# A change to a kernel

A Trainium2 kernel in Tile. Each change is traced through the code before it is run; then its result is given, and at the end why.

## The inputs

From the reference program:

~~~python
D_MODEL = 1024
BATCH = 1
SEQ = 256
DEPTH = 2
N_MIXERS = 2
N_A_LAYERS = (DEPTH + 1) // 2
N_B_LAYERS = DEPTH // 2
D_FF = ((8 * D_MODEL // 3 + 127) // 128) * 128
CHUNK = 128
A_DIM = 2 * D_MODEL
A_HEADS = 8
A_HEAD_DIM = A_DIM // A_HEADS
POOL_WINDOWS = (2, 4, 8, 16)
B_GROUPS = len(POOL_WINDOWS)
B_DIM = D_MODEL
B_GROUP_DIM = B_DIM // B_GROUPS
EPS = 1e-6
kernel_name = "hybrid_sgu_pool_macaron"
_first_inputs = setup_inputs
_narrow_inputs = setup_inputs
_drawn_inputs = setup_inputs
def setup_inputs(seed: int = 0) -> dict:
    key = jax.random.key(seed)
    ks = jax.random.split(key, 16)
    f32 = jnp.float32
    nrm = lambda k, shape, fan_in: jax.random.normal(k, shape, f32) * (fan_in ** -0.5)
    gain = lambda k, shape: 1.0 + 0.02 * jax.random.normal(k, shape, f32)
    return {
        "x": jax.random.normal(ks[0], (BATCH, SEQ, D_MODEL), f32),
        "ffn_norm": gain(ks[1], (DEPTH, 2, D_MODEL)),
        "ffn_w_in": nrm(ks[2], (DEPTH, 2, D_MODEL, 2 * D_FF), D_MODEL),
        "ffn_w_out": nrm(ks[3], (DEPTH, 2, D_FF, D_MODEL), D_FF),
        "mix_norm": gain(ks[4], (DEPTH, D_MODEL)),
        "a_w_in": nrm(ks[5], (N_A_LAYERS, D_MODEL, 2 * A_DIM), D_MODEL),
        "a_v_norm": gain(ks[6], (N_A_LAYERS, A_DIM)),
        "a_w_s": nrm(ks[7], (N_A_LAYERS, A_HEADS, CHUNK, CHUNK), CHUNK),
        "a_b_s": 1.0 + 0.02 * jax.random.normal(ks[8], (N_A_LAYERS, A_HEADS, CHUNK), f32),
        "a_w_out": nrm(ks[9], (N_A_LAYERS, A_DIM, D_MODEL), A_DIM),
        "b_w_in": nrm(ks[10], (N_B_LAYERS, D_MODEL, B_DIM), D_MODEL),
        "b_w_grp": nrm(ks[11], (N_B_LAYERS, B_GROUPS, B_GROUP_DIM, B_GROUP_DIM), B_GROUP_DIM),
        "b_scale": gain(ks[12], (N_B_LAYERS, B_DIM)),
        "b_w_out": nrm(ks[13], (N_B_LAYERS, B_DIM, D_MODEL), B_DIM),
        "final_norm": gain(ks[14], (D_MODEL,)),
    }
def setup_inputs(seed=0):
    import zlib
    import numpy as np
    out = dict(_first_inputs(seed))
    spreads = {}
    factors = {'ffn_norm': 3.848,
     'mix_norm': 3.021,
     'a_v_norm': 7.393,
     'a_b_s': 5.636,
     'b_scale': 5.43,
     'final_norm': 2.873}
    for name, (base, spread) in spreads.items():
        noise = np.random.default_rng([zlib.crc32(name.encode()), seed]).standard_normal(out[name].shape)
        drawn = base * np.exp(spread * noise) if base else spread * noise
        out[name] = __import__('jax').numpy.asarray(drawn.astype(out[name].dtype))
    for name, factor in factors.items():
        out[name] = (out[name] * factor).astype(out[name].dtype)
    return out
def setup_inputs(seed=0):
    out = dict(_narrow_inputs(seed))
    wider = {'a_v_norm': 4.45, 'a_b_s': 4.11, 'b_scale': 5.43, 'final_norm': 3.24}
    for name, times in wider.items():
        mean = out[name].mean()
        out[name] = (mean + times * (out[name] - mean)).astype(out[name].dtype)
    return out
def setup_inputs(seed=0):
    import zlib
    import numpy as np
    out = dict(_drawn_inputs(seed))
    spreads = {}
    factors = {}
    for name, (base, spread) in spreads.items():
        noise = np.random.default_rng([zlib.crc32(name.encode()), seed]).standard_normal(out[name].shape)
        drawn = base * np.exp(spread * noise) if base else spread * noise
        out[name] = __import__('jax').numpy.asarray(drawn.astype(out[name].dtype))
    for name, factor in factors.items():
        out[name] = (out[name] * factor).astype(out[name].dtype)
    return out
~~~

## The kernel

This version passes the check below.

~~~python
import math
from contextlib import ExitStack
import numpy as np
import concourse.bass as bass
import concourse.tile as tile
from concourse import mybir
from concourse.masks import make_identity
from concourse._compat import with_exitstack
F32 = mybir.dt.float32
F32R = mybir.dt.float32r
AF = mybir.ActivationFunctionType
ALU = mybir.AluOpType
P = 128
D = 1024
S = 256
FF = 2816
DEPTH = 2
EPS = 1e-6
NT = S // P
KD = D // P
A_DIM = 2 * D
HEADS = 8
HD = A_DIM // HEADS
WINDOWS = (2, 4, 8, 16)
NG = len(WINDOWS)
GD = D // NG
NCH = FF // 256
NA = 2 * A_DIM // 512
FFN_R = (0.5, None)
GELU_C = math.sqrt(2.0 / math.pi)
MIX_R = ((math.sqrt(0.044715), GELU_C, 0.5), ())
RAW_BUFS = 4
W_BUFS = 8
LAG = 4
LAG_MIX = 2
LAG_END = 2
PACE = 3
LOW = 2
HOP = 3
GATE = 10
T2K = 8
BATCH = 2
TURN = 6
TURN_MIX = 3
WAY = 14
LEFT, RIGHT = (tuple((t, h) for t in range(NT)) for h in range(2))
@with_exitstack
def trunk_kernel(
    ctx: ExitStack,
    tc: tile.TileContext,
    x_in: bass.AP,
    ffn_norm0: bass.AP,
    ffn_norm: bass.AP,
    ffn_w_in: bass.AP,
    ffn_w_out: bass.AP,
    mix_norm: bass.AP,
    a_w_in: bass.AP,
    a_v_norm: bass.AP,
    a_ws: bass.AP,
    a_bs: bass.AP,
    a_w_out: bass.AP,
    b_w_in: bass.AP,
    b_w_grp: bass.AP,
    b_scale: bass.AP,
    b_w_out: bass.AP,
    final_norm: bass.AP,
    band: bass.AP,
    inv_cnt: bass.AP,
    out: bass.AP,
):
    nc = tc.nc
    V, A, G, PE = nc.vector, nc.scalar, nc.gpsimd, nc.tensor
    const = ctx.enter_context(tc.tile_pool(name="const", bufs=1))
    rawp = ctx.enter_context(tc.tile_pool(name="rawp", bufs=RAW_BUFS))
    wp = ctx.enter_context(tc.tile_pool(name="wp", bufs=W_BUFS))
    hp = ctx.enter_context(tc.tile_pool(name="hp", bufs=1))
    gp = ctx.enter_context(tc.tile_pool(name="gp", bufs=24))
    sq = ctx.enter_context(tc.tile_pool(name="sq", bufs=2))
    hbm = ctx.enter_context(tc.tile_pool(name="hbm", bufs=2, space=bass.MemoryType.DRAM))
    tmp = ctx.enter_context(tc.tile_pool(name="tmp", bufs=2))
    tiny = ctx.enter_context(tc.tile_pool(name="tiny", bufs=4))
    pm = ctx.enter_context(tc.tile_pool(name="pm", bufs=6, space=bass.MemoryType.PSUM))
    pt = ctx.enter_context(tc.tile_pool(name="pt", bufs=2, space=bass.MemoryType.PSUM))
    x = [const.tile([P, D], F32, name=f"x{t}") for t in range(NT)]
    ident = const.tile([P, P], F32, name="ident")
    neg_half = const.tile([P, 1], F32, name="neg_half")
    gcol = const.tile([P, KD], F32, name="gcol")
    fl = "p k t -> p (k t)"
    def f32(ap):
        return ap.bitcast(F32)
    def t2k(name):
        return tmp.tile([P, 512], F32, name=name, tag="t2k", bufs=T2K)
    def g_tile(name, cols=None):
        return gp.tile(cols or [P, 2, S], F32R, name=name, tag="g2k")
    pending = []
    state = {"in": False, "cool": 0, "hush": 0, "loaded": 0, "half": 0, "piece": 0, "taken": 0, "free": 0}
    def later(n, fn):
        pending.append([n, fn])
    def tick(flush=False):
        if state["in"]:
            return
        state["in"] = True
        for p in pending:
            p[0] -= 1
        state["cool"] -= 1
        state["hush"] -= 1
        while True:
            due = [p for p in pending if flush or p[0] <= 0]
            if not due:
                break
            pending.remove(due[0])
            due[0][1]()
        pump()
        state["in"] = False
    def mm3(acc, ah, al, bh, bl, start, stop):
        PE.matmul(acc, lhsT=ah, rhs=bh, start=start, stop=False)
        PE.matmul(acc, lhsT=ah, rhs=bl, start=False, stop=False)
        PE.matmul(acc, lhsT=al, rhs=bh, start=False, stop=stop)
        tick()
    halves = []
    def by_unit(units):
        halves.extend(u[:, e * 1024:(e + 1) * 1024] for u in units for e in range(2))
    def by_pair(chunks):
        by_unit([c[u] for u in range(2) for c in chunks[:2]])
        by_unit([u for c in chunks[2:] for u in c])
    def by_column(units, lag):
        cut = len(units) - lag
        by_unit(units[:cut])
        halves.extend(u[:, e * 1024:(e + 1) * 1024] for e in range(2) for u in units[cut:])
    for i in range(DEPTH):
        j = i // 2
        (by_pair if i else lambda cs: by_unit(sum(cs, [])))([[ffn_w_in[2 * i, c, u] for u in range(2)] for c in range(NCH)])
        by_column([ffn_w_out[2 * i, u] for u in range(NCH)], LAG)
        if i % 2 == 0:
            by_pair([[a_w_in[j, c, u] for u in range(2)] for c in range(NA)])
            by_column([a_w_out[j, u] for u in range(A_DIM // 256)], LAG_MIX)
        else:
            by_unit([b_w_in[j, 0, u] for u in range(2)] + [b_w_grp[j]])
            by_unit([b_w_in[j, 1, u] for u in range(2)])
            by_column([b_w_out[j, u] for u in range(4)], LAG_MIX)
        by_pair([[ffn_w_in[2 * i + 1, c, u] for u in range(2)] for c in range(NCH)])
        by_column([ffn_w_out[2 * i + 1, u] for u in range(NCH)], LAG if i + 1 < DEPTH else LAG_END)
    raws, ws_ = {}, {}
    n_halves = len(halves)
    def fetch(parts=1):
        n = state["loaded"]
        if n == n_halves:
            return
        state["loaded"] += 1
        raws[n] = rawp.tile([P, 1024], F32, name="raw", tag="raw")
        w = 1024 // parts
        for e in range(parts):
            nc.sync.dma_start(raws[n][:, e * w:(e + 1) * w], halves[n][:, e * w:(e + 1) * w])
    def pieces(n):
        return 2 if n < 4 else 1
    def split_piece(now=False):
        n, q = state["half"], state["piece"]
        if q == 0:
            ws_[n] = tuple(wp.tile([P, 1024], F32R, name=f"w{e}", tag=f"w{e}") for e in ("hi", "lo"))
        hi, lo = ws_[n]
        raw = raws[n]
        w = 1024 // pieces(n)
        c = slice(q * w, (q + 1) * w)
        A.copy(hi[:, c], raw[:, c])
        last = q + 1 == pieces(n)
        state["half"], state["piece"] = (n + 1, 0) if last else (n, q + 1)
        def low():
            V.tensor_tensor(lo[:, c], raw[:, c], f32(hi[:, c]), op=ALU.subtract)
            if last:
                fetch()
        lows.append((n, low))
        later(LOW, lambda: run_low(low))
        if now:
            run_low(low)
    lows = []
    def run_low(low):
        while any(f is low for _, f in lows):
            lows.pop(0)[1]()
    def ahead():
        return state["half"] < min(n_halves, state["free"] + W_BUFS)
    def pump():
        if state["cool"] <= 0 and state["hush"] <= 0 and ahead():
            split_piece()
            state["cool"] = PACE if state["half"] - state["taken"] > 2 else PACE - 1
    def take(whole=True):
        n = state["taken"]
        state["taken"] += 1
        while whole and state["half"] <= n:
            assert state["half"] < state["free"] + W_BUFS
            split_piece()
        while whole and lows and lows[0][0] <= n:
            lows.pop(0)[1]()
        return ws_[n]
    def release():
        def f():
            state["free"] += 1
        later(1, f)
    def load_gain(src):
        g = tmp.tile([P, D], F32, name="gain", tag="gain")
        nc.sync.dma_start(g, src.partition_broadcast(P))
        return g
    def rsqrt(ms, tag):
        o = tiny.tile([P, 1], F32, name=tag, tag=tag, bufs=2)
        G.tensor_tensor(o, ms, neg_half, op=ALU.pow)
        return o
    def scaled(a, b, name):
        o = tiny.tile([P, 1], F32, name=name, tag="scaled", bufs=12)
        V.tensor_scalar(o, a, b, None, op0=ALU.mult)
        return o
    def split(ps, hi, lo, gap=1):
        A.copy(hi, ps)
        low = lambda: V.tensor_tensor(lo, ps, f32(hi), op=ALU.subtract)
        if gap:
            later(gap, low)
        else:
            low()
    def square(t, c):
        sq = t2k("sq")
        a = tiny.tile([P, 1], F32, name="ssq", bufs=6)
        A.activation(sq[:, :c.stop - c.start], x[t][:, c], AF.Square, scale=1.0 / 32.0, accum_out=a)
        return a
    def rstd(t, parts):
        ms = tiny.tile([P, 1], F32, name="ms")
        V.tensor_scalar(ms, parts[0], parts[1], EPS, op0=ALU.add, op1=ALU.add)
        return rsqrt(ms, f"rstd{t}")
    def norm_T(gain, factors, across=(), back=TURN):
        hT = [[None, None, None, []] for _ in range(NT)]
        ssq = {0: [], 1: []}
        def tiles(t, h):
            if h == 0:
                for e, n in enumerate(("hh", "hl")):
                    hT[t][e] = hp.tile([P, KD * P], F32R, name=f"{n}{t}", tag=f"{n}{t}")
            return hT[t][:2]
        def stat(t, h):
            ssq[t].append(square(t, slice(h * 512, (h + 1) * 512)))
            if h == 1:
                later(1, lambda: rows(t))
        def rows(t):
            r = hT[t][2] = rstd(t, ssq[t])
            later(1, lambda: hT[t][3].extend(scaled(r, r if f is None else f, f"r{t}") for f in factors))
        def first(t, h):
            ps = pt.tile([P, 4, P], F32, name="tp", tag="tp")
            for e in range(4):
                k = 4 * h + e
                PE.transpose(ps[:, e, :], x[t][:, k * P:(k + 1) * P], ident)
            c = slice(h * 512, (h + 1) * 512)
            hh, hl = tiles(t, h)
            xs = t2k("xs")
            g = gcol[:, 4 * h:4 * h + 4].unsqueeze(2).to_broadcast([P, 4, P])
            V.tensor_tensor(xs.rearrange("p (k t) -> p k t", k=4), ps, g, op=ALU.mult)
            def fin():
                A.copy(hh[:, c], xs)
                V.tensor_tensor(hl[:, c], xs, f32(hh[:, c]), op=ALU.subtract)
            return fin
        def half(t, h):
            c = slice(h * 512, (h + 1) * 512)
            xs = t2k("xs")
            V.tensor_tensor(xs, x[t][:, c], gain[0][:, c], op=ALU.mult)
            state["hush"] = 4
            def turn():
                ps = pt.tile([P, 512], F32, name="tp", tag="tp")
                for k in range(4):
                    PE.transpose(ps[:, k * P:(k + 1) * P], xs[:, k * P:(k + 1) * P], ident)
                hh, hl = tiles(t, h)
                split(ps, hh[:, c], hl[:, c])
                later(2, lambda: stat(t, h))
            def move():
                z = sq.tile([P, 4, 4, 32], F32, name="gq", tag="gq")
                V.transpose(z.rearrange("p q k i -> p k q i"), xs.rearrange("p (k q j) -> p k q j", k=4, q=4))
                e = sq.tile([P, 4, 4, 32], F32, name="ge", tag="ge")
                quadrants(z.rearrange("p q k i -> p q (k i)"), [e[32 * q:32 * q + 32].rearrange("p a k i -> p a (k i)") for q in range(4)], P, back)
                later(WAY, lambda: take_in(e))
            def take_in(e):
                hh, hl = (o[:, c].rearrange("p (k a i) -> p a k i", k=4, a=4) for o in tiles(t, h))
                A.copy(hh, e)
                later(1, lambda: V.tensor_tensor(hl, e, f32(hh), op=ALU.subtract))
            if (t, h) in across:
                later(1, move)
                later(2, lambda: stat(t, h))
            else:
                later(4, turn)
        return half, first, stat, hT
    def proj_in(chunks, hT, use, start):
        whole = state["taken"] > 0
        order = [(c, t, 4 * h) for h in range(2) for t in range(NT) for c in range(start)]
        order += [(c, t, 4 * h) for c in range(start, chunks) for t in range(NT) for h in range(2)]
        w, pss = {}, {}
        for c, t, k0 in order:
            if (c, t) not in pss:
                pss[c, t] = pm.tile([P, 512], F32, name="mm", tag="mm")
            for k in range(k0, k0 + 4):
                if (c, k // 2) not in w:
                    w[c, k // 2] = take(whole or c > 0)
                wh, wl = w[c, k // 2]
                cs = slice((k % 2) * 512, (k % 2 + 1) * 512)
                mm3(pss[c, t], hT[t][0][:, k * P:(k + 1) * P], hT[t][1][:, k * P:(k + 1) * P], wh[:, cs], wl[:, cs], k == 0, k == KD - 1)
                if t == NT - 1 and k % 2 == 1:
                    release()
            if k0:
                use(c, t, pss[c, t])
    def proj_out(n, lhs, scale, half, lag, tail=False):
        acc = [[pm.tile([P, 512], F32, name="mm", tag="mm") for _ in range(2)] for _ in range(NT)]
        left, right = slice(0, 512), slice(512, 1024)
        w = {}
        def part(u, t, c, a, u0, u1):
            e = c.start // 512
            if (u, e) not in w:
                w[u, e] = take()
            for j in range(2):
                k = 2 * u + j
                hi, lo = (o[:, j * 512 + c.start % 512:][:, :c.stop - c.start] for o in w[u, e])
                mm3(a, *lhs(k, t), hi, lo, k == 2 * u0, k == 2 * u1 - 1)
            if t == NT - 1 and c.stop % 512 == 0:
                release()
        def add(t, c, a):
            V.scalar_tensor_tensor(x[t][:, c], a, scale(t), x[t][:, c], op0=ALU.mult, op1=ALU.add)
        cut = n - lag
        split_sum = (NT - 1, 1) if tail else None
        for u in range(cut):
            for t in range(NT):
                for e, c in enumerate((left, right)):
                    part(u, t, c, acc[t][e], 0, cut if (t, e) == split_sum else n)
        if tail:
            later(2, lambda: add(NT - 1, right, acc[-1][1]))
            order = [(t, c, acc[t][e], 0) for t in range(NT) for e, c in enumerate((left, right))][:-1]
            for c in (slice(512, 768), slice(768, 1024)):
                order.append((NT - 1, c, pm.tile([P, 512], F32, name="mm", tag="mm")[:, 0:256], cut))
        else:
            order = [(t, c, acc[t][e], 0) for e, c in enumerate((left, right)) for t in range(NT)]
        for t, c, a, u0 in order:
            for u in range(cut, n):
                part(u, t, c, a, u0, n)
            add(t, c, a)
            half(t, c.start // 512)
    def quadrants(squares, to, n, turn):
        d = hbm.tile([P, 4, n], F32, name="dq", tag="dq")
        nc.sync.dma_start(d, squares)
        src = d.rearrange("(a j) q n -> q j a n", a=4)
        def back():
            for q in range(4):
                nc.sync.dma_start(to[q], src[q])
        later(turn, back)
    def turned(n, out, trip, closing=False):
        squares = {}
        def put(c, t, src):
            b, m = c // BATCH, min(BATCH, n - c // BATCH * BATCH)
            if b not in squares:
                squares[b] = sq.tile([P, 4, m, 2, NT, 32], F32, name="gq", tag="gq")
            V.transpose(
                squares[b][:, :, c % BATCH, :, t, :].rearrange("p q k i -> p k q i"),
                src.rearrange("p (k q j) -> p k q j", k=2, q=4),
            )
            if t == NT - 1 and c % BATCH == m - 1:
                later(2, lambda: move(b, m))
        def move(b, m):
            e = sq.tile([P, 4, m, 2, NT, 32], F32, name="ge", tag="ge")
            to = "p c k t i -> p (c k t i)"
            for q in range(4):
                for a in range(4):
                    (G if a % 2 else nc.sync).dma_start(e[32 * q:32 * q + 32, a].rearrange(to), squares[b][32 * a:32 * a + 32, q].rearrange(to))
            if closing and b == (n - 1) // BATCH:
                G.drain()
            for c in range(m):
                later(trip + 3 * c, lambda c=c: take_in(b * BATCH + c, e[:, :, c]))
        def take_in(c, e):
            hi, lo = g_tile("gh"), g_tile("gl")
            src = e.rearrange("p a k t i -> p a (k t) i")
            to = "p k (t a i) -> p a (k t) i"
            h, l = (x.rearrange(to, t=NT, a=4) for x in (hi, lo))
            A.copy(h, src)
            later(1, lambda: V.tensor_tensor(l, src, f32(h), op=ALU.subtract))
            out[c] = hi, lo
        return put
    def ffn(i, hT, half, start, tail=False):
        gT, rh, r2 = {}, {}, {}
        put = turned(NCH, gT, 32, closing=tail)
        def use(c, t, ps):
            if c == 0:
                rh[t], r2[t] = hT[t][3]
            th = tmp.tile([P, 256], F32, name="th", tag="c1k", bufs=2)
            A.activation(th, ps[:, 0:256], AF.Tanh, scale=rh[t])
            def mul():
                s = tmp.tile([P, 256], F32, name="s", tag="c1k", bufs=2)
                V.scalar_tensor_tensor(s, th, 1.0, ps[:, 0:256], op0=ALU.add, op1=ALU.mult)
                g = tmp.tile([P, 256], F32, name="g", tag="g1k", bufs=4)
                V.scalar_tensor_tensor(g, s, r2[t], ps[:, 256:512], op0=ALU.mult, op1=ALU.mult)
                later(1, lambda: put(c, t, g))
            later(1, mul)
        proj_in(NCH, hT, use, start)
        def lhs(k, t):
            hi, lo = gT[k // 2]
            return hi[:, k % 2, t * P:(t + 1) * P], lo[:, k % 2, t * P:(t + 1) * P]
        proj_out(NCH, lhs, lambda t: 0.25, half, LAG_END if tail else LAG, tail)
    def prep_a(j):
        vn = load_gain(a_v_norm[j, 0:D])
        wm = tmp.tile([P, HEADS, P], F32, name="wm", tag="wm", bufs=1)
        nc.sync.dma_start(wm, a_ws[j])
        bs = tiny.tile([P, HEADS], F32, name="bs", bufs=1)
        nc.sync.dma_start(bs, a_bs[j])
        G.affine_select(
            out=wm, in_=wm, compare_op=ALU.is_ge, fill=0.0, base=0,
            pattern=[[0, HEADS], [1, P]], channel_multiplier=-1,
        )
        return [vn], wm, bs
    def mixer_a(j, hT, half, prep, next_gain):
        vn_g, wm, bs = prep
        vn_g.append(load_gain(a_v_norm[j, D:2 * D]))
        r, vs, ssq, yT, ws, k_sq, k_th, half_r, rv = {}, {}, {0: [], 1: []}, {}, {}, {}, {}, {}, {}
        def gelu2(ps, t, o, after=None):
            a = t2k("ga")
            A.activation(a, ps, AF.Square, scale=k_sq[t])
            def s1():
                V.scalar_tensor_tensor(a, a, 1.0, ps, op0=ALU.add, op1=ALU.mult)
                later(HOP, s2)
            def s2():
                A.activation(o, a, AF.Tanh, scale=k_th[t])
                later(HOP, s3)
            def s3():
                V.scalar_tensor_tensor(o, o, 1.0, ps, op0=ALU.add, op1=ALU.mult)
                if after:
                    later(HOP, lambda: after(a))
            later(HOP, s1)
        def v_scale(t):
            ms = ssq[t][0]
            for q in ssq[t][1:]:
                s2 = tiny.tile([P, 1], F32, name="ssum")
                V.tensor_tensor(s2, ms, q, op=ALU.add)
                ms = s2
            hr2 = tiny.tile([P, 1], F32, name="hr2")
            V.tensor_scalar(hr2, r[t], r[t], 0.5, op0=ALU.mult, op1=ALU.mult)
            m = tiny.tile([P, 1], F32, name="msv")
            V.tensor_scalar(m, ms, hr2, EPS, op0=ALU.mult, op1=ALU.add)
            q = rsqrt(m, "rv")
            def fin():
                rv[t] = tiny.tile([P, 1], F32, name=f"rvr{t}", bufs=1)
                V.tensor_scalar(rv[t], q, r[t], 0.5, op0=ALU.mult, op1=ALU.mult)
                later(0, lambda: gate_weights(t, 0))
            later(1, fin)
        def gate_weights(t, q):
            wsh, wsl = g_tile("wsh", [P, 4, P]), g_tile("wsl", [P, 4, P])
            A.activation(wsh, wm[:, 4 * q:4 * q + 4, :], AF.Copy, scale=rv[t])
            for e in range(4):
                ws[t, 4 * q + e] = wsh[:, e, :], wsl[:, e, :]
            def low():
                V.scalar_tensor_tensor(wsl, wm[:, 4 * q:4 * q + 4, :], rv[t], f32(wsh), op0=ALU.mult, op1=ALU.subtract)
            later(1, low)
        def use(c, t, ps):
            if c == 0:
                r[t] = hT[t][2]
                k_sq[t], k_th[t], half_r[t] = hT[t][3]
            if c < 4:
                v = t2k("v")
                def after(sq):
                    a = tiny.tile([P, 1], F32, name="ssv", bufs=8)
                    A.activation(sq, v, AF.Square, scale=1.0 / 64.0, accum_out=a)
                    ssq[t].append(a)
                    vg = t2k("vg")
                    G.tensor_tensor(vg, v, vn_g[c // 2][:, (c % 2) * 512:(c % 2 + 1) * 512], op=ALU.mult)
                    vh, vl = g_tile("vh", [P, 512]), g_tile("vl", [P, 512])
                    later(HOP, lambda: split(vg, vh, vl, HOP))
                    vs[c, t] = vh, vl
                    if c == 3:
                        later(1, lambda: v_scale(t))
                gelu2(ps, t, v, after)
                return
            q = c - 4
            u = us[q, t] = t2k("u")
            gelu2(ps, t, u)
            if t == 0 and q == 1:
                for t_ in range(NT):
                    later(6 + t_, lambda t_=t_: gate_weights(t_, 1))
                later(8, next_gain)
            if t == NT - 1:
                for t_ in range(NT):
                    later(GATE + t_, lambda t_=t_: gate(q, t_))
        us = {}
        put = turned(HEADS, yT, 24)
        def gate(q, t):
            vh, vl = vs[q, t]
            pg = pt.tile([P, 512], F32, name="tp", tag="tp")
            for e in range(2):
                cs = slice(e * HD, (e + 1) * HD)
                mm3(pg[:, cs], *ws[t, 2 * q + e], vh[:, cs], vl[:, cs], True, True)
            def mul():
                for e in range(2):
                    hd = 2 * q + e
                    cs = slice(e * HD, (e + 1) * HD)
                    y = tmp.tile([P, HD], F32, name="y", tag="g1k", bufs=4)
                    V.scalar_tensor_tensor(y, pg[:, cs], bs[:, hd:hd + 1], us[q, t][:, cs], op0=ALU.add, op1=ALU.mult)
                    later(1 + e, lambda hd=hd, y=y: put(hd, t, y))
            later(3, mul)
        proj_in(NA, hT, use, 2)
        def lhs(k, t):
            hi, lo = yT[k // 2]
            return hi[:, k % 2, t * P:(t + 1) * P], lo[:, k % 2, t * P:(t + 1) * P]
        proj_out(A_DIM // 256, lhs, lambda t: half_r[t], half, LAG_MIX)
    def prep_b(j):
        braw = tmp.tile([P, NG, 384], F32, name="braw", tag="wm", bufs=1)
        nc.sync.dma_start(braw, band)
        sc = tiny.tile([P, KD], F32, name="sc", bufs=1)
        nc.sync.dma_start(sc, b_scale[j])
        return braw, sc
    def mixer_b(j, hT, half, prep, next_gain):
        braw, sc = prep
        ic = tmp.tile([P, NG, S], F32, name="gain", tag="gain")
        nc.sync.dma_start(ic.rearrange("p g t -> p (g t)"), inv_cnt.partition_broadcast(P))
        later(3, next_gain)
        bm = []
        def bands():
            for g in range(NG):
                b = g_tile("bm", [P, 384])
                A.copy(b, braw[:, g, :])
                bm.append(b)
        later(10, bands)
        ph, plo = {}, {}
        def use(c, t, ps):
            h, l = g_tile("ph", [P, 512]), g_tile("pl", [P, 512])
            r = hT[t][2]
            A.activation(h, ps, AF.Copy, scale=r)
            ph[c, t], plo[c, t] = h, l
            later(1, lambda: V.scalar_tensor_tensor(l, ps, r, f32(h), op0=ALU.mult, op1=ALU.subtract))
            if t == NT - 1:
                for e in range(2):
                    later(3 + e, lambda g=2 * c + e: pools(g))
                    later(8 + 2 * e, lambda g=2 * c + e: group(g))
            if c == 0 and t == NT - 1:
                grp.extend(take() for _ in range(2))
        pool, yT, grp = {}, {}, []
        def pools(g):
            ps = pt.tile([P, 2, S], F32, name="tp", tag="tp")
            for m in range(2):
                c, cs = g // 2, slice((g % 2) * 256 + m * P, (g % 2) * 256 + (m + 1) * P)
                PE.matmul(ps[:, m, :], lhsT=ph[c, 0][:, cs], rhs=bm[g][:, 0:S], start=True, stop=False)
                PE.matmul(ps[:, m, :], lhsT=plo[c, 0][:, cs], rhs=bm[g][:, 0:S], start=False, stop=False)
                PE.matmul(ps[:, m, P:S], lhsT=ph[c, 1][:, cs], rhs=bm[g][:, S:S + P], start=False, stop=False)
                PE.matmul(ps[:, m, P:S], lhsT=plo[c, 1][:, cs], rhs=bm[g][:, S:S + P], start=False, stop=True)
            pf = t2k("pf").rearrange("p (k t) -> p k t", k=2)
            for m in range(2):
                V.tensor_tensor(pf[:, m, :], ps[:, m, :], ic[:, g, :], op=ALU.mult)
            h, l = g_tile("qh"), g_tile("ql")
            later(1, lambda: split(pf.rearrange(fl), h.rearrange(fl), l.rearrange(fl)))
            pool[g] = h, l
        def group(g):
            gh, gl = grp[g // 2]
            ps = pt.tile([P, 2, S], F32, name="tp", tag="tp")
            for m in range(2):
                for k in range(2):
                    base = g % 2 * 512 + k * 256 + m * P
                    w_h, w_l = gh[:, base:base + P], gl[:, base:base + P]
                    mm3(ps[:, m, :], w_h, w_l, pool[g][0][:, k, :], pool[g][1][:, k, :], k == 0, k == 1)
            h, l = g_tile("gh"), g_tile("gl")
            for m in range(2):
                s_ = sc[:, 2 * g + m:2 * g + m + 1]
                A.activation(h[:, m, :], ps[:, m, :], AF.Copy, scale=s_)
            def low():
                for m in range(2):
                    s_ = sc[:, 2 * g + m:2 * g + m + 1]
                    V.scalar_tensor_tensor(l[:, m, :], ps[:, m, :], s_, f32(h[:, m, :]), op0=ALU.mult, op1=ALU.subtract)
            later(1, low)
            yT[g] = h, l
            if g % 2 == 1:
                release()
        def lhs(k, t):
            hi, lo = yT[k // 2]
            return hi[:, k % 2, t * P:(t + 1) * P], lo[:, k % 2, t * P:(t + 1) * P]
        proj_in(2, hT, use, 0)
        proj_out(4, lhs, lambda t: 1.0, half, LAG_MIX)
    def final_norm_of(gain):
        xl, xr, ssq = {}, {}, {0: [], 1: []}
        def half(t, h):
            n = len(ssq[t])
            last = t == NT - 1
            c = [slice(0, 512), slice(512, 768) if last else slice(512, 1024), slice(768, 1024)][n]
            done = c.stop == D
            ssq[t].append(square(t, c))
            if n < 2:
                (xr if n else xl)[t] = t2k("xs")
            to = xr[t][:, c.start - 512:c.stop - 512] if n else xl[t]
            V.tensor_tensor(to, x[t][:, c], gain[0][:, c], op=ALU.mult)
            if not done:
                if n == 1:
                    e = tiny.tile([P, 1], F32, name="sse")
                    V.tensor_tensor(e, ssq[t][0], ssq[t][1], op=ALU.add)
                    ssq[t][0] = e
                return
            r = rstd(t, [ssq[t][0], ssq[t][n]])
            ol, or_ = t2k("o"), t2k("o")
            V.tensor_scalar(ol, xl[t], r, None, op0=ALU.mult)
            nc.sync.dma_start(out[t * P:(t + 1) * P, 0:512], ol)
            A.activation(or_[:, 0:320], xr[t][:, 0:320], AF.Copy, scale=r)
            V.tensor_scalar(or_[:, 320:512], xr[t][:, 320:512], r, None, op0=ALU.mult)
            nc.scalar.dma_start(out[t * P:(t + 1) * P, 512:1024], or_)
        return half
    E = mybir.EngineType
    with tc.manual_schedule(engines={E.PE, E.Activation, E.DVE, E.Pool, E.SP}):
        def load_x(t, h):
            c = slice(h * 512, (h + 1) * 512)
            nc.sync.dma_start(x[t][:, c], x_in[t * P:(t + 1) * P, c])
        nc.scalar.dma_start(gcol, ffn_norm0)
        load_x(0, 0)
        load_x(0, 1)
        fetch(2)
        load_x(1, 0)
        fetch(2)
        fetch()
        load_x(1, 1)
        fetch()
        warm = tmp.tile([P, 512], mybir.dt.bfloat16, name="warm", tag="t2k", bufs=T2K)
        V.memset(warm, 0.0)
        wps = pm.tile([P, 512], F32, name="mm", tag="mm")
        def keep_warm(n):
            for _ in range(n):
                PE.matmul(wps, lhsT=warm[:, 0:P], rhs=warm, start=True, stop=True)
        make_identity(nc, ident)
        G.memset(neg_half, -0.5)
        table = tiny.tile([P, 1], F32, name="table")
        A.activation(table, neg_half, AF.Tanh)
        keep_warm(6)
        _, first, stat, hT = norm_T(None, FFN_R)
        f0 = first(0, 0)
        f1 = first(0, 1)
        f0()
        for _ in range(2):
            split_piece(True)
        keep_warm(6)
        state["hush"] = 8
        def second():
            f = first(1, 0)
            for _ in range(2):
                split_piece(True)
            f()
            f1()
        def third():
            for _ in range(2):
                split_piece(True)
            f = first(1, 1)
            for _ in range(2):
                split_piece(True)
            f()
        later(1, second)
        later(4, third)
        later(7, lambda: [stat(0, h) for h in range(2)])
        later(9, lambda: [stat(1, h) for h in range(2)])
        def gain_of(src):
            g = []
            return g, lambda: g.append(load_gain(src))
        prep = []
        for i in range(DEPTH):
            g, get = gain_of(mix_norm[i])
            half, _, _, nxt = norm_T(g, MIX_R[i % 2], LEFT + (RIGHT if i % 2 == 0 else ()))
            later(120, get)
            later(150, lambda: prep.append((prep_a if i % 2 == 0 else prep_b)(i // 2)))
            ffn(2 * i, hT, half, 2 if i else 1)
            hT = nxt
            g, get = gain_of(ffn_norm[i, 1])
            half, _, _, nxt = norm_T(g, FFN_R, RIGHT, TURN_MIX)
            (mixer_a if i % 2 == 0 else mixer_b)(i // 2, hT, half, prep[i], get)
            hT = nxt
            g, get = gain_of(ffn_norm[i + 1, 0] if i + 1 < DEPTH else final_norm)
            later(120, get)
            if i + 1 < DEPTH:
                half, _, _, nxt = norm_T(g, FFN_R, LEFT + RIGHT)
            else:
                half, nxt = final_norm_of(g), None
            ffn(2 * i + 1, hT, half, 2, tail=i + 1 == DEPTH)
            hT = nxt
        tick(flush=True)
def _band():
    m = np.zeros((P, NG, 384), np.float32)
    inv = np.zeros((NG, S), np.float32)
    t = np.arange(S)
    for g, w in enumerate(WINDOWS):
        cnt = np.minimum(t + 1, w)
        inv[g] = (1.0 / cnt).astype(np.float32)
        s = np.arange(S)[:, None]
        full = ((s <= t[None]) & (s > t[None] - w)).astype(np.float32)
        full -= np.diag(cnt).astype(np.float32)
        m[:, g, :S] = full[:P]
        m[:, g, S:] = full[P:, P:]
    return m, inv.reshape(-1)
def _layout(inputs):
    a = {k: np.asarray(v) for k, v in inputs.items()}
    o = {}
    o["x"] = a["x"].reshape(S, D)
    o["ffn_norm0"] = a["ffn_norm"][0, 0].reshape(KD, P).T
    o["ffn_norm"] = a["ffn_norm"]
    w = a["ffn_w_in"].reshape(2 * DEPTH, 2, 4, P, 2, NCH, 256)
    o["ffn_w_in"] = w.transpose(0, 5, 1, 3, 2, 4, 6).reshape(2 * DEPTH, NCH, 2, P, 2048)
    def rows(w, n):
        k = w.shape[-2] // 256
        return w.reshape(n, k, 2, P, 2, 512).transpose(0, 1, 3, 4, 2, 5).reshape(n, k, P, 2048)
    def cols(w):
        n, c = w.shape[0], w.shape[-1] // 512
        return w.reshape(n, 2, 4, P, c, 512).transpose(0, 4, 1, 3, 2, 5).reshape(n, c, 2, P, 2048)
    o["ffn_w_out"] = rows(a["ffn_w_out"], 2 * DEPTH)
    o["mix_norm"] = a["mix_norm"]
    w = a["a_w_in"]
    o["a_w_in"] = cols(np.concatenate([w[..., A_DIM:], w[..., :A_DIM]], axis=-1))
    o["a_v_norm"] = a["a_v_norm"]
    o["a_w_s"] = a["a_w_s"].transpose(0, 3, 1, 2)
    o["a_b_s"] = a["a_b_s"].transpose(0, 2, 1)
    o["a_w_out"] = rows(a["a_w_out"], a["a_w_out"].shape[0])
    o["b_w_in"] = cols(a["b_w_in"])
    n = a["b_w_grp"].shape[0]
    o["b_w_grp"] = a["b_w_grp"].reshape(n, NG, 2, P, GD).transpose(0, 3, 1, 2, 4).reshape(n, P, 2048)
    o["b_scale"] = a["b_scale"].reshape(n, KD, P).transpose(0, 2, 1)
    o["b_w_out"] = rows(a["b_w_out"], n)
    o["final_norm"] = a["final_norm"]
    o["band"], o["inv_cnt"] = _band()
    return {k: np.ascontiguousarray(v) for k, v in o.items()}
def kernel(**inputs):
    import concourse.bacc as _bacc
    from concourse.bass_utils import run_bass_kernel_spmd as _run
    nc = _bacc.Bacc("TRN2", target_bir_lowering=False, num_devices=1)
    arrays, args = {}, []
    for name, a in _layout(inputs).items():
        arrays[f"in_{name}"] = a
        args.append(nc.dram_tensor(f"in_{name}", a.shape, mybir.dt.from_np(a.dtype), kind="ExternalInput").ap())
    args.append(nc.dram_tensor("out_0", (S, D), F32, kind="ExternalOutput").ap())
    with tile.TileContext(nc) as tc:
        trunk_kernel(tc, *args)
    r = _run(nc, [arrays], core_ids=[0])
    return r.results[0]["out_0"].reshape(1, S, D)
~~~

## The check

Each version is built for the chip and then run in the instruction-level simulator with its race detector on. The run must end, and the outputs must be finite and agree with the reference within bounds. A version can fail by a data race, a semaphore race, a deadlock, NaN or inf, wrong values, a read of memory that it has not written, or a refusal by the build. The simulator fills memory that was never written with NaN and refuses most reads of bytes that still belong to an earlier tile. Tile gives a tile its slot at its first write; tiles of one tag take their slots in the order in which the code first writes them, while other ready work may be reordered; a deadlock over slots is found when the kernel is built. The race detector takes semaphore waits and drains, with what follows from them, as order. Queue order serves between TensorE's matmuls and transposes, except in the row-tile case below; on another engine it does not order a compute instruction's write after an earlier compute instruction's read, whatever the distance. It also counts as data races, when nothing orders them, two engines on one PSUM bank and 32-partition quadrant, reads included; two matmuls from different row tiles of one tiling mode into one bank and quadrant; and two Pool instructions in which different Q7 cores both read or both write the same 16 partitions, the cores being counted from each operand's start partition. A wait on an engine's compute instruction covers its earlier compute instructions. Most reads of SBUF or PSUM bytes last written under another tensor's name are refused, padding included.

## Change 1, to the kernel above

~~~diff
--- before.py
+++ after.py
@@ -30,6 +30,7 @@
 GELU_C = math.sqrt(2.0 / math.pi)
 MIX_R = ((math.sqrt(0.044715), GELU_C, 0.5), ())
 RAW_BUFS = 4
+WARM = 12
 W_BUFS = 8
 LAG = 4
 LAG_MIX = 2
@@ -49,6 +50,7 @@
     ctx: ExitStack,
     tc: tile.TileContext,
     x_in: bass.AP,
+    x_cols: bass.AP,
     ffn_norm0: bass.AP,
     ffn_norm: bass.AP,
     ffn_w_in: bass.AP,
@@ -225,12 +227,15 @@
         return rsqrt(ms, f"rstd{t}")
     def norm_T(gain, factors, across=(), back=TURN):
         hT = [[None, None, None, []] for _ in range(NT)]
+        wide = {}
         ssq = {0: [], 1: []}
+        def new_tiles(t):
+            return [hp.tile([P, KD * P], F32R, name=f"{n}{t}", tag=f"{n}{t}") for n in ("hh", "hl")]
         def tiles(t, h):
             if h == 0:
-                for e, n in enumerate(("hh", "hl")):
-                    hT[t][e] = hp.tile([P, KD * P], F32R, name=f"{n}{t}", tag=f"{n}{t}")
-            return hT[t][:2]
+                wide[t] = new_tiles(t)
+                hT[t][:2] = [[o[:, k * P:(k + 1) * P] for k in range(KD)] for o in wide[t]]
+            return wide[t]
         def stat(t, h):
             ssq[t].append(square(t, slice(h * 512, (h + 1) * 512)))
             if h == 1:
@@ -238,20 +243,18 @@
         def rows(t):
             r = hT[t][2] = rstd(t, ssq[t])
             later(1, lambda: hT[t][3].extend(scaled(r, r if f is None else f, f"r{t}") for f in factors))
-        def first(t, h):
-            ps = pt.tile([P, 4, P], F32, name="tp", tag="tp")
-            for e in range(4):
-                k = 4 * h + e
-                PE.transpose(ps[:, e, :], x[t][:, k * P:(k + 1) * P], ident)
-            c = slice(h * 512, (h + 1) * 512)
-            hh, hl = tiles(t, h)
-            xs = t2k("xs")
-            g = gcol[:, 4 * h:4 * h + 4].unsqueeze(2).to_broadcast([P, 4, P])
-            V.tensor_tensor(xs.rearrange("p (k t) -> p k t", k=4), ps, g, op=ALU.mult)
-            def fin():
-                A.copy(hh[:, c], xs)
-                V.tensor_tensor(hl[:, c], xs, f32(hh[:, c]), op=ALU.subtract)
-            return fin
+        def first(k, xk):
+            if k % 4 == 0:
+                wide[k // 4] = new_tiles(k // 4)
+            hi, lo = (o[:, k % 4 * S:(k % 4 + 1) * S] for o in wide[k // 4])
+            g = gcol[:, k:k + 1]
+            A.activation(hi, xk, AF.Copy, scale=g)
+            V.scalar_tensor_tensor(lo, xk, g, f32(hi), op0=ALU.mult, op1=ALU.subtract)
+            for t in range(NT):
+                for e, o in enumerate((hi, lo)):
+                    if k == 0:
+                        hT[t][e] = []
+                    hT[t][e].append(o[:, t * P:(t + 1) * P])
         def half(t, h):
             c = slice(h * 512, (h + 1) * 512)
             xs = t2k("xs")
@@ -280,20 +283,36 @@
             else:
                 later(4, turn)
         return half, first, stat, hT
-    def proj_in(chunks, hT, use, start):
-        whole = state["taken"] > 0
-        order = [(c, t, 4 * h) for h in range(2) for t in range(NT) for c in range(start)]
-        order += [(c, t, 4 * h) for c in range(start, chunks) for t in range(NT) for h in range(2)]
+    def head_chunk(hT, use):
+        ps = [pm.tile([P, 512], F32, name="mm", tag="mm") for _ in range(NT)]
+        for k in range(KD):
+            if k % 2 == 0:
+                wh, wl = take(False)
+            cs = slice((k % 2) * 512, (k % 2 + 1) * 512)
+            for t in range(NT):
+                PE.matmul(ps[t], lhsT=hT[t][0][k], rhs=wh[:, cs], start=k == 0, stop=False)
+                PE.matmul(ps[t], lhsT=hT[t][1][k], rhs=wh[:, cs], start=False, stop=False)
+            tick()
+            for t in range(NT):
+                PE.matmul(ps[t], lhsT=hT[t][0][k], rhs=wl[:, cs], start=False, stop=k == KD - 1)
+            tick()
+            if k % 2 == 1:
+                release()
+        for t in range(NT):
+            later(6 + 6 * t, lambda t=t: use(0, t, ps[t]))
+    def proj_in(chunks, hT, use, start, c0=0):
+        order = [(c, t, 4 * h) for h in range(2) for t in range(NT) for c in range(c0, start)]
+        order += [(c, t, 4 * h) for c in range(max(c0, start), chunks) for t in range(NT) for h in range(2)]
         w, pss = {}, {}
         for c, t, k0 in order:
             if (c, t) not in pss:
                 pss[c, t] = pm.tile([P, 512], F32, name="mm", tag="mm")
             for k in range(k0, k0 + 4):
                 if (c, k // 2) not in w:
-                    w[c, k // 2] = take(whole or c > 0)
+                    w[c, k // 2] = take()
                 wh, wl = w[c, k // 2]
                 cs = slice((k % 2) * 512, (k % 2 + 1) * 512)
-                mm3(pss[c, t], hT[t][0][:, k * P:(k + 1) * P], hT[t][1][:, k * P:(k + 1) * P], wh[:, cs], wl[:, cs], k == 0, k == KD - 1)
+                mm3(pss[c, t], hT[t][0][k], hT[t][1][k], wh[:, cs], wl[:, cs], k == 0, k == KD - 1)
                 if t == NT - 1 and k % 2 == 1:
                     release()
             if k0:
@@ -386,7 +405,9 @@
                 V.scalar_tensor_tensor(g, s, r2[t], ps[:, 256:512], op0=ALU.mult, op1=ALU.mult)
                 later(1, lambda: put(c, t, g))
             later(1, mul)
-        proj_in(NCH, hT, use, start)
+        if not start:
+            head_chunk(hT, use)
+        proj_in(NCH, hT, use, start, 0 if start else 1)
         def lhs(k, t):
             hi, lo = gT[k // 2]
             return hi[:, k % 2, t * P:(t + 1) * P], lo[:, k % 2, t * P:(t + 1) * P]
@@ -593,19 +614,26 @@
         return half
     E = mybir.EngineType
     with tc.manual_schedule(engines={E.PE, E.Activation, E.DVE, E.Pool, E.SP}):
-        def load_x(t, h):
-            c = slice(h * 512, (h + 1) * 512)
-            nc.sync.dma_start(x[t][:, c], x_in[t * P:(t + 1) * P, c])
+        def load_x(t):
+            nc.sync.dma_start(x[t], x_in[t * P:(t + 1) * P, :])
         nc.scalar.dma_start(gcol, ffn_norm0)
-        load_x(0, 0)
-        load_x(0, 1)
+        xT = [t2k("xT") for _ in range(KD // 2)]
+        def load_xT(k0, k1):
+            o = xT[k0 // 2][:, k0 % 2 * S:k0 % 2 * S + (k1 - k0) * S]
+            nc.sync.dma_start(o, x_cols[:, k0 * S:k1 * S])
+        raws[0] = rawp.tile([P, 1024], F32, name="raw", tag="raw")
+        state["loaded"] = 1
+        for e in range(2):
+            c = slice(e * 512, (e + 1) * 512)
+            load_xT(e, e + 1)
+            nc.sync.dma_start(raws[0][:, c], halves[0][:, c])
+        load_xT(2, 4)
         fetch(2)
-        load_x(1, 0)
-        fetch(2)
+        load_xT(4, 6)
         fetch()
-        load_x(1, 1)
+        load_xT(6, 8)
         fetch()
-        warm = tmp.tile([P, 512], mybir.dt.bfloat16, name="warm", tag="t2k", bufs=T2K)
+        warm = tmp.tile([P, 512], mybir.dt.bfloat16, name="warm", tag="c1k", bufs=2)
         V.memset(warm, 0.0)
         wps = pm.tile([P, 512], F32, name="mm", tag="mm")
         def keep_warm(n):
@@ -615,32 +643,16 @@
         G.memset(neg_half, -0.5)
         table = tiny.tile([P, 1], F32, name="table")
         A.activation(table, neg_half, AF.Tanh)
-        keep_warm(6)
+        keep_warm(WARM)
         _, first, stat, hT = norm_T(None, FFN_R)
-        f0 = first(0, 0)
-        f1 = first(0, 1)
-        f0()
-        for _ in range(2):
+        for k in range(KD):
+            first(k, xT[k // 2][:, k % 2 * S:(k % 2 + 1) * S])
             split_piece(True)
-        keep_warm(6)
-        state["hush"] = 8
-        def second():
-            f = first(1, 0)
-            for _ in range(2):
-                split_piece(True)
-            f()
-            f1()
-        def third():
-            for _ in range(2):
-                split_piece(True)
-            f = first(1, 1)
-            for _ in range(2):
-                split_piece(True)
-            f()
-        later(1, second)
-        later(4, third)
-        later(7, lambda: [stat(0, h) for h in range(2)])
-        later(9, lambda: [stat(1, h) for h in range(2)])
+        load_x(0)
+        later(10, lambda: load_x(1))
+        state["hush"] = 6
+        for t in range(NT):
+            later(18 + 6 * t, lambda t=t: [stat(t, h) for h in range(2)])
         def gain_of(src):
             g = []
             return g, lambda: g.append(load_gain(src))
@@ -650,7 +662,7 @@
             half, _, _, nxt = norm_T(g, MIX_R[i % 2], LEFT + (RIGHT if i % 2 == 0 else ()))
             later(120, get)
             later(150, lambda: prep.append((prep_a if i % 2 == 0 else prep_b)(i // 2)))
-            ffn(2 * i, hT, half, 2 if i else 1)
+            ffn(2 * i, hT, half, 2 if i else 0)
             hT = nxt
             g, get = gain_of(ffn_norm[i, 1])
             half, _, _, nxt = norm_T(g, FFN_R, RIGHT, TURN_MIX)
@@ -682,6 +694,7 @@
     a = {k: np.asarray(v) for k, v in inputs.items()}
     o = {}
     o["x"] = a["x"].reshape(S, D)
+    o["x_cols"] = o["x"].T.reshape(KD, P, S).transpose(1, 0, 2).reshape(P, KD * S)
     o["ffn_norm0"] = a["ffn_norm"][0, 0].reshape(KD, P).T
     o["ffn_norm"] = a["ffn_norm"]
     w = a["ffn_w_in"].reshape(2 * DEPTH, 2, 4, P, 2, NCH, 256)
~~~

### Trace

1. Hunks in order.
 - `WARM = 12` is added, and a parameter `x_cols` follows `x_in`.
 - `norm_T`: `wide` holds the hp tiles (tags hh0, hl0, hh1, hl1, one slot each). `hT[t][0]` and `hT[t][1]` become lists of eight [P,128] slices.
 - `first(k, xk)` replaces PE transposes with one ACT and one DVE instruction per k.
 - `head_chunk` is new: two `mm` PSUM tiles, weight halves 0 to 3.
 - `proj_in` loses `whole`, gains `c0` and indexes lists. `ffn` calls `head_chunk` when `start` is 0.
 - Prologue: four `xT` tiles on tag t2k, hand-loaded `raws[0]`, whole-row `load_x`, `warm` on tag c1k, new `later` delays.
 - `_layout` adds `x_cols`.

2. Arguments and layout. The dict gives x, x_cols, ffn_norm0, matching the signature. `o["x"].T.reshape(KD, P, S).transpose(1, 0, 2)` puts x[t, 128k+p] at [p, 256k+t]. `gcol[p, k]` is the gain of 128k+p, so `gcol[:, k:k+1]` is the right per-partition scalar.

3. Are all of the xT bytes written before they are read? `load_xT(0,1)` fills xT[0] columns 0:256 and `load_xT(1,2)` fills 256:512. `load_xT(2,4)`, `(4,6)` and `(6,8)` fill xT[1], xT[2] and xT[3], 0:512 each. `first` reads `xT[k // 2][:, k % 2 * S:...]`, so k=0 reads xT[0] 0:256 and k=7 reads xT[3] 256:512. All is covered, under the same names.

4. `first`. For k=0, `wide[0]` is made and `hT[t][e] = []` is set once per (t, e); k=4 makes `wide[1]`. For k=5 the slice is columns 256:512 of hh1, then split into t=0 and t=1 parts. Eight appends per list give index k. Four k of 256 columns are exactly 1024. ACT writes hi = x*g as float32r; DVE writes lo = xk*g - hi. Every operand is in SBUF and starts at partition 0, so the Trainium skill's quadrant hang for two DVE inputs does not arise.

5. Does the new meaning of hh0 (k 0..3 for both t) clash with the next norm's hh0? Its single slot is rewritten from `tiles(t, 0)`, reached through `half` in `proj_out`, after every `proj_in` matmul has been written. The old readers therefore stand earlier in PE order, and the tile's release covers them all.

6. Later norms: `hT[t][:2] = [[...8 slices], [...8 slices]]` keeps four entries, and `wide[t]` serves h=1 as `hT[t][:2]` did. For these norms only `proj_in` indexes entries 0 and 1; entries 2 and 3 are unchanged.

7. Weights. `raws[0]` plus `loaded = 1`, then three fetches, fill the four raw slots. `pieces(n)` is 2 for n<4, so eight `split_piece(True)` calls split halves 0..3, with each raw loaded earlier. The last low of half n fetches n+4, after its own read of the slot. The delayed `run_low` finds nothing in `lows` and does nothing. `take(False)` in `head_chunk` returns ws_[0..3], all complete. For i=0 the order is `by_unit(sum(cs, []))`, so these four are chunk 0, and chunk 1 takes 4..7.

8. `head_chunk` sums. For each t: hh·wh (start only at k=0), hl·wh, hh·wl (stop at k=7). These are the same three products as `mm3`. ps[0] and ps[1] are separate bank-sized tiles, so the start flag on one does not clear the other's written bits (the Trainium skill: clearing is per bank and quadrant). Chunk 0 is not repeated: `proj_in` starts at c=1 with `c0=1` and an empty first list.

9. Is `hT[t][3]` filled before `use(0, t)` unpacks it? There are two ticks per k, so 16 in `head_chunk`. `stat(0)` falls at tick 18, rows at 19, factors at 20; `use(0,0)` was registered after tick 16 with 6, hence tick 22. For t=1: stat 24, rows 25, factors 26, use at 28. Both are in time.

10. Does chunk 1 need `rh` earlier than that? (1,0) runs ticks 17..24, and `use(1,0)` comes after 24, with rh[0] set at 22. (1,1) runs 25..32, and its use comes after 32, with rh[1] set at 28. Puts come as (0,0) at 24, (1,0) at 26, (0,1) at 30, (1,1) at 34. `move` fires only on (1,1), so all four blocks of the batch are written by then.

11. x itself. `load_x(0)` is written before the loop and `load_x(1)` at tick 10; the squares read at 18 and 24, and the residual add is far later. On SP, `load_x(0)` sits behind fetches 4..7, which wait on lows written earlier. No cycle forms.

12. Slots. t2k: four xT, then four `sq`, making eight; xT's readers are all in the prologue. c1k: `warm` is 512 bf16, 1024 bytes, equal to `th`. Its twelve matmuls precede any `th`, so its slot frees. With th at 22, s at 23, th after 24, s at 25, th at 28, s at 29, no more than two live at once. mm: wps, ps0, ps1, (1,0), (1,1), (2,0) fill six; (2,1) takes wps's, and (3,0) starts at tick 49, while ps0's last reader is at 23.

13. wp: half 8 reuses half 0's tiles only when `half < free + 8`, with `release` coming after both tokens' matmuls of the odd k. At tick 6 hush reaches 0 and half 4 is split; raws[4] exists. The assert in `take` holds, since by chunk 1 `free` has reached 3 or more and `half` is about 8.

14. Removed blocks: the transposes in `first` carried the only early use of `ident` and tag tp; `ident` remains for `turn`, and tag tp for `turn`, `pools`, `group` and `gate`. `wps` is written only and never read, as a PE-only bank.

15. Weighing: every new read has an earlier writer, and each slot wait points backwards in the written order. The riskiest access is `rh[t], r2[t] = hT[t][3]` under the new delays; `later(6 + 6 * t, ...)` against `later(18 + 6 * t, ...)` closes it with two ticks to spare. The forecast is that the version will pass.

Verdict before the run: it passes the check (chance of passing: 90 in 100).

### Result

The version passed the check. It also gave the right result on a Trainium2 chip.

## Why change 1 passed

A near version deadlocked:

~~~text
DeadlockException: Deadlock detected!
Tile s_330 (needed by I-331, InstTensorScalarPtr from kernel.py::403) is waiting for a slot of tag 'c1k' of pool 'tmp' (bufs=2); all of that tag's slots are held by th_320, th_325.
Tile raw_361 (needed by I-362, InstDMACopy from kernel.py::155) is waiting for a slot of tag 'raw' (without tag= or offset=, a tile's tag is its name) of pool 'rawp' (bufs=4); all of that tag's slots are held by raw_256, raw_286, raw_309, raw_328.
If the tiles on a line above must be live at the same time, raise bufs= for their tag or give some of them another tag.
  line 733, in kernel: with tile.TileContext(nc) as tc:
~~~

From that version to this one:

~~~diff
--- before.py
+++ after.py
@@ -300,5 +300,5 @@
                 release()
         for t in range(NT):
-            later(6 + t, lambda t=t: use(0, t, ps[t]))
+            later(6 + 6 * t, lambda t=t: use(0, t, ps[t]))
     def proj_in(chunks, hT, use, start, c0=0):
         order = [(c, t, 4 * h) for h in range(2) for t in range(NT) for c in range(c0, start)]
@@ -649,9 +649,9 @@
             first(k, xT[k // 2][:, k % 2 * S:(k % 2 + 1) * S])
             split_piece(True)
-            if k in (1, 3):
-                load_x(k // 2)
+        load_x(0)
+        later(10, lambda: load_x(1))
         state["hush"] = 6
         for t in range(NT):
-            later(14 + 2 * t, lambda t=t: [stat(t, h) for h in range(2)])
+            later(18 + 6 * t, lambda t=t: [stat(t, h) for h in range(2)])
         def gain_of(src):
             g = []
~~~

The easiest place to break was tag `c1k` (bufs=2), which `th` and `s` share (and `warm`, earlier). `th` is read by the instruction that writes `s`, so its slot cannot free before `s` has one.

The line that keeps it right is `later(6 + 6 * t, ...)`. `use(0,0)` runs at tick 22 and its `mul` writes `s` at 23. `use(1,0)` follows tick 24, with `s` at 25. `use(0,1)` runs at 28, with `s` at 29. At most two tiles are live.

In the near version `later(6 + t, ...)` puts `use(0,1)` at tick 23. It was queued before the `mul` that `use(0,0)` adds at 22, so it runs first and its `th` takes the second slot. The message shows this: `s_330` waits while `th_320` and `th_325` hold both slots.

The `raw` line is likely a consequence: a raw slot frees only after its `low` on the Vector engine, whose fixed order is stuck at `s`.

The second hunk moves the x loads and the `stat` ticks. By the code the near `stat` ticks, 14 and 16, were early enough for `rh`. The slot rule comes from the message; the tick order comes from the code.

The trace in hindsight. The forecast was right. Step 12 decided it: `th` at 22, `s` at 23, `th` after 24, `s` at 25, `th` at 28, `s` at 29 recounts correctly, and two `c1k` slots suffice.

Steps 9, 10 and 13 recount the same: factors at 20 and 26 before uses at 22 and 28, puts at 24, 26, 30 and 34, `free` at 3 and `half` at 8 entering chunk 1.

Step 15 ranked `rh[t], r2[t] = hT[t][3]` as riskiest; the near version failed on `c1k` instead, at the same delay line. The pass settles steps 11 and 13, which argued that no slot or queue cycle forms. No step rested on left-out lines.

To carry over. When a change delays callbacks that allocate from a small shared tag, list the first writes in the order the pending list runs them. Check that a second producer cannot take the last slot before the first producer's consumer, which needs a slot of the same tag.
